# A change to a kernel

A Trainium2 kernel in Tile. Each change is traced through the code before it is run; then its result is given, and at the end why.

## The inputs

From the reference program:

~~~python
D_MODEL = 1024
BATCH = 1
SEQ = 1024
DEPTH = 2
N_MIXERS = 2
N_DIFF = (DEPTH + 1) // 2
N_GLA = DEPTH // 2
DIFF_HEADS = 8
DIFF_HEAD_DIM = 64
DIFF_V_DIM = 2 * DIFF_HEAD_DIM
DIFF_WIDTH = DIFF_HEADS * 2 * DIFF_HEAD_DIM
ROPE_THETA = 10000.0
Q_BLOCK = 128
LAMBDA_INIT_STD = 0.1
GLA_HEADS = 4
GLA_KEY_DIM = D_MODEL // 2
GLA_VAL_DIM = D_MODEL
GLA_DK = GLA_KEY_DIM // GLA_HEADS
GLA_DV = GLA_VAL_DIM // GLA_HEADS
GLA_GATE_RANK = 16
GLA_GATE_TEMP = 16.0
GLA_CHUNK = 64
D_FF = 2816
CONV_WIDTH = 3
NORM_EPS = 1e-6
kernel_name = 'hybrid_diffattn_gla_convffn'
_drawn_inputs = setup_inputs
def setup_inputs(seed: int = 0) -> dict:
    key = jax.random.key(seed)
    ks = jax.random.split(key, 20)
    f32 = jnp.float32
    def w(k, shape, fan_in):
        return jax.random.normal(k, shape, f32) * (fan_in ** -0.5)
    def gain(k, shape):
        return 1.0 + 0.01 * jax.random.normal(k, shape, f32)
    return {
        'x': jax.random.normal(ks[0], (BATCH, SEQ, D_MODEL), f32),
        'norm_mix': gain(ks[1], (DEPTH, D_MODEL)),
        'norm_ffn': gain(ks[2], (DEPTH, D_MODEL)),
        'norm_final': gain(ks[3], (D_MODEL,)),
        'diff_w_qkv': w(ks[4], (N_DIFF, D_MODEL, 3 * DIFF_WIDTH), D_MODEL),
        'diff_w_o': w(ks[5], (N_DIFF, DIFF_WIDTH, D_MODEL), DIFF_WIDTH),
        'diff_lambda': LAMBDA_INIT_STD * jax.random.normal(ks[6], (N_DIFF, 4, DIFF_HEAD_DIM), f32),
        'diff_subln': gain(ks[7], (N_DIFF, DIFF_V_DIM)),
        'gla_w_in': w(ks[8], (N_GLA, D_MODEL, 2 * GLA_KEY_DIM + 2 * GLA_VAL_DIM), D_MODEL),
        'gla_w_a1': w(ks[9], (N_GLA, D_MODEL, GLA_GATE_RANK), D_MODEL),
        'gla_w_a2': w(ks[10], (N_GLA, GLA_GATE_RANK, GLA_KEY_DIM), GLA_GATE_RANK),
        'gla_b_a': 0.1 * jax.random.normal(ks[11], (N_GLA, GLA_KEY_DIM), f32),
        'gla_norm': gain(ks[12], (N_GLA, GLA_DV)),
        'gla_w_o': w(ks[13], (N_GLA, GLA_VAL_DIM, D_MODEL), GLA_VAL_DIM),
        'ffn_w_up': w(ks[14], (DEPTH, D_MODEL, 2 * D_FF), D_MODEL),
        'ffn_conv_w': w(ks[15], (DEPTH, CONV_WIDTH, 2 * D_FF), CONV_WIDTH),
        'ffn_conv_b': 0.01 * jax.random.normal(ks[16], (DEPTH, 2 * D_FF), f32),
        'ffn_w_down': w(ks[17], (DEPTH, D_FF, D_MODEL), D_FF),
    }
def setup_inputs(seed=0):
    import zlib
    import numpy as np
    out = dict(_drawn_inputs(seed))
    spreads = {}
    factors = {'norm_mix': 3.114,
     'norm_ffn': 5.679,
     'norm_final': 35.906,
     'diff_subln': 5.497,
     'gla_norm': 64.0,
     'ffn_conv_b': 5.743,
     'gla_b_a': 2.875}
    for name, (base, spread) in spreads.items():
        noise = np.random.default_rng([zlib.crc32(name.encode()), seed]).standard_normal(out[name].shape)
        drawn = base * np.exp(spread * noise) if base else spread * noise
        out[name] = __import__('jax').numpy.asarray(drawn.astype(out[name].dtype))
    for name, factor in factors.items():
        out[name] = (out[name] * factor).astype(out[name].dtype)
    return out
~~~

## The kernel

This version passes the check below. Parts that the changes do not touch are left out, as marked.

~~~python
import math
from contextlib import ExitStack, contextmanager, nullcontext
import numpy as np
import concourse.bass as bass
import concourse.tile as tile
from concourse import mybir
from concourse._compat import with_exitstack
F32 = mybir.dt.float32
F32R = mybir.dt.float32r
I32 = mybir.dt.int32
AF = mybir.ActivationFunctionType
ALU = mybir.AluOpType
PSUM = bass.MemoryType.PSUM
DRAM = bass.MemoryType.DRAM
P = 128
D = 1024
T = 1024
NT = T // P
KT = D // P
EPS = 1e-6
HEADS = 8
ROPE_THETA = 10000.0
LAMBDA_INIT = 0.8 - 0.6 * math.exp(-0.3 * 0)
NEG = -1.0e30
GH = 4
DK = 128
DV = 256
CH = 128
NCH = T // CH
LEVELS = (64, 32, 16, 8, 4, 2, 1)
FF = 2816
NF = FF // P
UNITS = (0, 1, 1, 0, 1, 1, 1, 1)
UNITS_LAST = (1, 1, 1, 1, 1, 1, 1, 2)
UNITS_FIRST = (0, 0, 1, 1, 1, 1, 1, 1)
@with_exitstack
def trunk(ctx, tc, x, norm_mix, norm_ffn, norm_final, wqk, wv, w_o, lam_in, subln,
# ... lines 38 to 40 left out
    const = ctx.enter_context(tc.tile_pool(name="const", bufs=1))
    wpool = ctx.enter_context(tc.tile_pool(name="wpool", bufs=2))
    small = ctx.enter_context(tc.tile_pool(name="small", bufs=4))
    slots = ctx.enter_context(tc.tile_pool(name="slots", bufs=1))
    psb = ctx.enter_context(tc.tile_pool(name="psb", bufs=2, space=PSUM))
    psm = ctx.enter_context(tc.tile_pool(name="psm", bufs=4, space=PSUM))
    dram = ctx.enter_context(tc.tile_pool(name="dram", bufs=1, space=DRAM))
    ident = const.tile([P, P], F32, name="ident")
    ones_f = const.tile([P, P], F32, name="ones_f")
    nc.vector.memset(ones_f, 1.0)
    ones = const.tile([P, P], F32R, name="ones")
    nc.vector.tensor_copy(ones, ones_f)
    mhalf = const.tile([P, 1], F32, name="mhalf")
    nc.vector.memset(mhalf, -0.5)
    XH = const.tile([P, KT, T], F32R, name="XH")
    XL = const.tile([P, KT, T], F32R, name="XL")
    o_scr = dram.tile([2 * HEADS, P, T], F32, name="o_scr")
    h_scr = dram.tile([NT, P, D], F32, name="h_scr")
    r_scr = dram.tile([2, NT, P, D], F32, name="r_scr")
    g_scr = dram.tile([2, NF, P, T], F32, name="g_scr")
    def f32(ap):
        return ap.bitcast(F32)
    def slot(i, name, dt=F32, shape=None):
        return slots.tile(shape or [P, 1024], dt, name=name, tag=f"s{i}")
    class Ring:
        def __init__(self, ids, dt=F32):
            self.ids, self.n, self.dt = ids, 0, dt
        def __call__(self, name, shape=None, dt=None):
            i = self.ids[self.n % len(self.ids)]
            self.n += 1
            return slot(i, name, dt or self.dt, shape)
    def mm_ps(name):
        return psm.tile([P, 512], F32, name=name, tag="mm")
    def big_ps(name):
        return psb.tile([P, 1024], F32, name=name, tag="big")
    last_load = []
    def staged(src):
        st = wpool.tile([P, 1024], F32, name="st", tag="st", bufs=3)
        last_load.append(nc.sync.dma_start(st, src))
        return st
    order, loaded = [], []
    def prefetch(eng_lo=None):
        while len(loaded) < 2 and order and order[0] is not None:
            s = order.pop(0)
            loaded.append((s, split_w(s, eng_lo)))
    def load_w(src, eng_lo=None):
        prefetch(eng_lo)
        s, w = loaded.pop(0)
        assert str(s) == str(src), (s, src)
        return w
    def split_w(src, eng_lo=None):
        st = staged(src)
        hi, lo = (wpool.tile([P, 1024], F32R, name="w" + z, tag="w" + z, bufs=2) for z in "hl")
        nc.scalar.copy(hi, st)
        (eng_lo or nc.gpsimd).tensor_tensor(lo, st, f32(hi), op=ALU.subtract)
        return hi, lo
    def split(st, ih, il, name, eng_lo=None):
        h, lo = slot(ih, name + "h", F32R), slot(il, name + "l", F32R)
        nc.scalar.copy(h, st)
        (eng_lo or nc.gpsimd).tensor_tensor(lo, st, f32(h), op=ALU.subtract)
        return h, lo
    queue = []
    @contextmanager
    def in_order(new=False):
        with tc.issue_after(queue[-1]) if queue and not new else nullcontext():
            yield
        queue[:] = [next(i for i in reversed(nc.cur_bb.bb.instructions) if i.engine == mybir.EngineType.PE)]
    def mm3(ps, ah, al, bh, bl, first, last, **kw):
        nc.tensor.matmul(ps, lhsT=ah, rhs=bh, start=first, stop=False, **kw)
        nc.tensor.matmul(ps, lhsT=ah, rhs=bl, start=False, stop=False, **kw)
        nc.tensor.matmul(ps, lhsT=al, rhs=bh, start=False, stop=last, **kw)
    def project_T(ps, w, hf):
        wh, wl = (z.rearrange("p (k c) -> p k c", k=KT) for z in w)
        for k in range(KT):
            mm3(ps, wh[:, k, :], wl[:, k, :], XH[:, k, half(hf)], XL[:, k, half(hf)],
                k == 0, k == KT - 1)
    def project_tok(ps, w2, t):
        for k in range(KT):
            wh, wl = (z.rearrange("p (k c) -> p k c", k=4) for z in w2[k // 4])
            tok = slice(t * P, (t + 1) * P)
            mm3(ps, XH[:, k, tok], XL[:, k, tok], wh[:, k % 4, :], wl[:, k % 4, :],
                k == 0, k == KT - 1)
    def half(hf):
        return slice(512 * hf, 512 * hf + 512)
    def load_gain(src):
        return staged(src.broadcast_to([P, D]))
    def norm_rs(src, squares):
        ss = small.tile([P, 1], F32, name="ss")
        nc.scalar.activation(squares, src, AF.Square, accum_out=ss)
        ms = small.tile([P, 1], F32, name="ms")
        nc.vector.tensor_scalar(ms, ss, 1.0 / D, EPS, op0=ALU.mult, op1=ALU.add)
        rs = small.tile([P, 1], F32, name="rs")
        nc.gpsimd.tensor_tensor(rs, ms, mhalf, op=ALU.pow)
        return rs
    def norm_scale(src, hn, gain):
        rs = norm_rs(src, hn)
        nc.vector.scalar_tensor_tensor(hn, src, rs, gain, op0=ALU.mult, op1=ALU.mult)
        return hn
    def norm_halves(src, hn, gain):
        ss = small.tile([P, 2], F32, name="ss2")
# ... lines 141 to 143 left out
        ms = small.tile([P, 1], F32, name="ms")
        nc.vector.scalar_tensor_tensor(ms, ss[:, 0:1], EPS, ss[:, 1:2], op0=ALU.add, op1=ALU.add)
        rs = small.tile([P, 1], F32, name="rs")
# ... lines 147 to 151 left out
    def norm_to_X(hn, t):
        for g in range(2):
            pt = mm_ps("pt")
            for j in range(4):
                k = 4 * g + j
                nc.tensor.transpose(pt[:, j * P:(j + 1) * P], hn[:, k * P:(k + 1) * P], ident)
            pv = pt.rearrange("p (a b) -> p a b", a=4)
            dst = (slice(None), slice(4 * g, 4 * g + 4), slice(t * P, (t + 1) * P))
            nc.scalar.copy(XH[dst], pv)
            nc.vector.tensor_tensor(XL[dst], pv, f32(XH[dst]), op=ALU.subtract)
    class Blocks:
        def __init__(self, layer):
            self.tmp = TMP[layer]
            self.s = {n: [[slot(S_SLOTS[layer][n][2 * z + i], f"{n}{z}{i}", F32R, [P, 2, 512]) for i in range(2)]
                          for z in range(2)] for n in ("S2", "S3", "S4")}
        def parts(self, n):
            if n in self.s:
                return [[(2 * i, z) for i, z in enumerate(p)] for p in self.s[n]]
            d, tok = {"A11": (0, 0), "A12": (4, 0), "A22": (4, 1), "S1": (0, 1)}[n]
            return [[(0, X[:, d:d + 4, half(tok)])] for X in (XH, XL)]
        def operand(self, n, z, k):
            views = self.parts(n)[z]
            first, v = views[k // 2 if len(views) == 2 else 0]
            return v[:, k - first, :]
        def put(self, n, src, t):
            pt = mm_ps("pt")
            for k in range(4):
                nc.tensor.transpose(pt[:, k * P:(k + 1) * P], src[:, k * P:(k + 1) * P], ident)
            pv = pt.rearrange("p (a b) -> p a b", a=4)
            tok = slice(t * P, (t + 1) * P)
            for (k, hi), (_, lo) in zip(*self.parts(n)):
                ks = pv[:, k:k + hi.shape[1], :]
                nc.scalar.copy(hi[:, :, tok], ks)
                nc.vector.tensor_tensor(lo[:, :, tok], ks, f32(hi[:, :, tok]), op=ALU.subtract)
        def first_row(self, h0, t):
            for i, n in enumerate(("A11", "A12")):
                self.put(n, h0[:, half(i)], t)
        def sums(self, h0, h1, t):
            a11, a12, a21, a22 = h0[:, half(0)], h0[:, half(1)], h1[:, half(0)], h1[:, half(1)]
            s3 = slot(self.tmp, "tmp")[:, half(t % 2)]
            eng = nc.vector if t == 3 else nc.gpsimd
            nc.gpsimd.tensor_tensor(s3, a11, a21, op=ALU.subtract)
            eng.tensor_tensor(a21, a21, a22, op=ALU.add)
            eng.tensor_tensor(a11, a21, a11, op=ALU.subtract)
            nc.gpsimd.tensor_tensor(a12, a12, a11, op=ALU.subtract)
            return (("A22", a22), ("S2", a11), ("S3", s3), ("S1", a21), ("S4", a12))
        def others(self, blocks, t):
            for n, src in blocks:
                self.put(n, src, t)
    waiting = []
    def flush(lag=0):
        while len(waiting) > lag:
            norm_to_X(*waiting.pop(0))
    def split_rows(src, i):
        hl = slot(i, "hl", F32R, [P, 2, 512])
        nc.vector.tensor_copy(hl[:, 0, :], src)
        nc.vector.tensor_tensor(hl[:, 1, :], src, f32(hl[:, 0, :]), op=ALU.subtract)
        return hl
    def rstd_rows(hl, y, tmp, n):
        ss = mm_ps("ssp")
        nc.tensor.matmul(ss, lhsT=ones, rhs=hl[:, 0, :], start=True, stop=False)
        nc.tensor.matmul(ss, lhsT=ones, rhs=hl[:, 1, :], start=False, stop=True)
        nc.vector.tensor_scalar(tmp, ss, 1.0 / n, EPS, op0=ALU.mult, op1=ALU.add)
        nc.scalar.activation(y, tmp, AF.Ln)
        nc.scalar.activation(y, y, AF.Exp, scale=-0.5)
        nc.vector.scalar_tensor_tensor(tmp, tmp, -0.5, y, op0=ALU.mult, op1=ALU.mult)
        nc.vector.tensor_tensor(tmp, tmp, y, op=ALU.mult)
        nc.vector.scalar_tensor_tensor(y, tmp, 1.5, y, op0=ALU.add, op1=ALU.mult)
    def accumulate_tiles(res, ts, pairs):
        ps = [mm_ps("pacc") for _ in range(2 * len(ts))]
        for n, ((gh, gl), (wh, wl)) in enumerate(pairs):
            for i, p in enumerate(ps):
                tok, dh = slice(ts[i // 2] * P, (ts[i // 2] + 1) * P), i % 2
                mm3(p, gh[:, tok], gl[:, tok], wh[:, half(dh)], wl[:, half(dh)],
                    n == 0, n == len(pairs) - 1)
        for i, p in enumerate(ps):
            r, dh = res[ts[i // 2]], i % 2
            nc.vector.tensor_tensor(r[:, half(dh)], p, r[:, half(dh)], op=ALU.add)
    def accumulate_tile(res, t, pairs):
        for dh in range(2):
            ps = mm_ps("pacc")
            for n, ((gh, gl), (wh, wl)) in enumerate(pairs):
                tok = slice(t * P, (t + 1) * P)
                mm3(ps, gh[:, tok], gl[:, tok], wh[:, half(dh)], wl[:, half(dh)],
                    n == 0, n == len(pairs) - 1)
            nc.vector.tensor_tensor(res[t][:, half(dh)], ps, res[t][:, half(dh)], op=ALU.add)
    RES = ((0, 1, 2, 3, 20, 21, 4, 5), (0, 1, 18, 3, 4, 5, 19, 20))
    G_SLOTS = ({0: (8, 9), 1: (10, 12), 2: (11, 22), 3: (23, 24), 4: (25, 14), 5: (10, 12), 6: (13, 26), 7: (6, 7)},
               {0: (8, 9), 1: (26, 10), 2: (2, 21), 3: (27, 12), 4: (11, 13), 5: (26, 10), 6: (24, 25), 7: (22, 23)})
    W_SLOTS = ({4: (15, 16), 5: (8, 9)}, {2: (14, 15), 3: (16, 17), 5: (8, 9)})
    HN = ((2, 4, 3), (18, 19, 3))
    TMP = (5, 20)
    HN2 = ((3, 4, 5), (3, 19, 20))
    S_SLOTS = ({"S2": (14, 15, 16, 17), "S3": (18, 19, 22, 25), "S4": (11, 24, 23, 27)},
               {"S2": (14, 15, 16, 17), "S3": (6, 7, 2, 21), "S4": (12, 13, 27, 11)})
    UP_W = ((0, 20, 10, 12, 13, 26, 6), (0, 4, 26, 10, 24, 25, 22))
    UP_T = (7, 23)
    UP_C = ((8, 9, 7), (8, 9, 23))
    UP_U = ((4, 3, 5), (19, 3, 20))
    UP_R = ((1, 21), (1, 5))
    UP_R2 = ((2,), (18,))
    RES2 = ((14, 15, 16, 17, 18, 19, 22, 11), (14, 15, 16, 17, 6, 7, 2, 12))
    DOWN = (((0, 20, 10, 12), (13, 26, 6, 25), (24, 23, 27, 2), (1, 21, 8, 9)),
            ((0, 4, 26, 10), (24, 25, 22, 21), (13, 27, 11, 18), (1, 5, 8, 9)))
    class OutProjection:
        def __init__(self, layer, w_out, base, res_src):
            self.layer = layer
            self.slots, self.w_slots = G_SLOTS[layer], W_SLOTS[layer]
            self.w_out, self.base, self.res_src = w_out, base, res_src
            self.res, self.g, self.pairs = [None] * NT, {}, {}
            self.raw, self.late = {}, []
        def put(self, k, cols, y):
            if k not in self.g:
                ih, il = self.slots[k]
                self.g[k] = slot(ih, "gh", F32R), slot(il, "gl", F32R)
            gh, gl = self.g[k]
            nc.scalar.copy(gh[:, cols], y)
            nc.vector.tensor_tensor(gl[:, cols], y, f32(gh[:, cols]), op=ALU.subtract)
        def stage(self, k):
            if k not in self.g and k not in self.raw:
                self.raw[k] = [staged(o_scr[self.base + k])] + ([staged(self.w_out[k])] if k in self.w_slots else [])
        def prepare(self, ks):
            for k in ks:
                self.stage(k)
                g = self.g.get(k)
                if g is None:
                    g = split(self.raw[k].pop(0), *self.slots[k], "g", None if k == 2 else nc.vector)
                if k in self.w_slots:
                    w = split(self.raw[k].pop(0) if k in self.raw else staged(self.w_out[k]), *self.w_slots[k], "w")
                else:
                    w = load_w(self.w_out[k])
                self.pairs[k] = g, w
# ... lines 284 to 286 left out
            def load(t):
                self.res[t] = slot(RES[self.layer][t], f"res{t}")
                nc.sync.dma_start(self.res[t], self.res_src(t))
            def begin():
                with tc.issue_after(last_load[-1].ins):
                    for t in early:
                        load(t)
                self.prepare((0, 1))
            def unit(t):
                if t in late:
                    load(t)
                accumulate_tile(self.res, t, [self.pairs[0], self.pairs[1]])
                if t == early[-1]:
                    self.stage(2)
                if t == late[0]:
                    self.prepare((2,))
# ... lines 303 to 321 left out
            def tile(t):
                with in_order():
                    accumulate_tile(res, t, pairs)
                nc.sync.dma_start(r_scr[layer, t], res[t])
                return norm_rs(res[t], big_ps("squares"))
            def scale(t, rs):
                h = hn("hn")
                nc.vector.scalar_tensor_tensor(h, res[t], rs, gain, op0=ALU.mult, op1=ALU.mult)
                if t % 4 < 2:
                    res[t + 2] = slot(RES[layer][t], f"res{t + 2}")
                    nc.sync.dma_start(res[t + 2], r_scr[layer, t + 2])
                return h
# ... lines 334 to 350 left out
            def last():
                with in_order():
                    X.others(blocks, 3)
            return X, last
    class UpWeights:
        def __init__(self, layer):
            self.layer, self.raw, self.n, self.w = layer, {}, 0, {}
        def start(self):
            self.fetch(0)
            r1 = self.raw[0][0]
            self.block(0, "B11", r1[:, half(0)])
            self.block(0, "B21", r1[:, half(1)])
        def fetch(self, f):
            raw = self.raw[f] = [wpool.tile([P, 1024], F32, name="st", tag="st", bufs=3) for _ in range(3 if f else 2)]
            nc.sync.dma_start(raw[0], wup[self.layer, f])
            nc.sync.dma_start(raw[1], wup[self.layer, NF + f])
        def block(self, f, n, src):
            i, places = self.n % 11, UP_W[self.layer]
            self.n += 1
            tag = "w" + "hl"[(i - 7) % 2]
            w = (slot(places[i], f"uw{i}", F32R) if i < 7 else
                 wpool.tile([P, 1024], F32R, name=tag, tag=tag, bufs=2))
            nc.scalar.copy(w[:, half(0)], src)
            nc.gpsimd.tensor_tensor(w[:, half(1)], src, f32(w[:, half(0)]), op=ALU.subtract)
            self.w[f, n] = w
# ... lines 376 to 389 left out
        def others(self, f):
            _, r2, t = self.raw.pop(f)
            self.block(f, "T1", t[:, half(0)])
            self.block(f, "B22", r2[:, half(0)])
            self.block(f, "T4", t[:, half(1)])
    def ffn(layer, X, last_blocks, up, gain_src, after):
        cv = const.tile([P, 2 * NF, 4], F32, name="cv", tag="cv")
# ... lines 397 to 399 left out
        def product(ps, f, a, b, first):
            w = up.w.pop((f, b))
            with in_order():
                for k in range(4):
                    hi, lo = (slice(z * 512 + k * P, z * 512 + (k + 1) * P) for z in range(2))
                    mm3(ps, w[:, hi], w[:, lo], X.operand(a, 0, k), X.operand(a, 1, k),
                        first and k == 0, k == 3, skip_group_check=not first)
        U = {}
        def begin(f):
            x, y, rv = mm_ps("ps_x"), mm_ps("ps_y"), r_ring("rv")
            cg, cu = c_ring("cg"), c_ring("cu")
            product(x, f, "A11", "B11", True)
            nc.scalar.copy(rv[:, one], x)
            if f:
                third(f - 1)
            product(y, f, "A12", "B21", True)
            nc.vector.tensor_tensor(cg[:, one], y, rv[:, one], op=ALU.add)
            U[f] = x, rv, cg, cu
        def middle(f):
            x, rv, cg, cu = U[f]
            z = big_ps("ps_z")[:, one]
            U[f] += z,
            r2 = r2_ring("r2")[:, one]
            product(x, f, "S2", "T2", False)
            nc.scalar.copy(rv[:, two], x)
            product(z, f, "S3", "T3", True)
            product(x, f, "S1", "T1", False)
            nc.scalar.copy(r2, x)
            nc.vector.tensor_tensor(cu[:, two], z, r2, op=ALU.add)
        def third(f):
            x, _, _, cu, _ = U[f]
            product(x, f, "S4", "B22", False)
            nc.scalar.copy(cu[:, one], x)
# ... lines 433 to 470 left out
        def places(f):
            n = f % 6
            if n < 4:
                return [slot(i, z, F32R) for i, z in zip(DOWN[layer][n], ("gh", "gl", "wdh", "wdl"))]
            return [z[:, 2 * (n - 4) + i, :] for i in range(2) for z in (XH, XL)]
        def down(f):
            gh, gl, wh, wl = places(f)
            for hi, lo, src in ((wh, wl, wdn[layer, f]), (gh, gl, g_scr[layer, f])):
                st = staged(src)
                nc.scalar.copy(hi, st)
                nc.gpsimd.tensor_tensor(lo, st, f32(hi), op=ALU.subtract)
            pairs[f] = (gh, gl), (wh, wl)
        groups = [(0, 1), (2, 3, 4)] + [(f, f + 1) for f in range(5, NF - 3, 2)]
        assert groups[-1][-1] == NF - 4
# ... lines 485 to 504 left out
    def rope_stack_units(h, st, parts=False):
        roped, vt = [temps("qr"), temps("kr")], temps("vt")
        sh = slot(12, "sh")
        QL = slot(9 + 2 * (h % 2), "ql", F32R)
        QH = [slot(4 * (h % 2) + m, f"qh{m}", F32R) for m in range(2)]
        KS = [slot(4 * (h % 2) + 2 + m, f"ks{m}", F32R) for m in range(2)]
        vh, vl = (slot(18 + i, "v" + "hl"[i], F32R) for i in range(2))
        st[h] = QH, QL, KS, vh, vl
        W = {}
        lo, up = slice(0, 64), slice(64, 128)
        def rope(s, hf):
            ps = mm_ps("psq")
            project_T(ps, W[s], hf)
            cols = half(hf)
            nc.vector.stream_shuffle(sh[:, cols], ps, [(i + 16) % 32 for i in range(32)])
            r = roped[s][:, cols]
            nc.vector.tensor_tensor(r, ps, st["cos"][:, cols], op=ALU.mult)
            nc.gpsimd.tensor_tensor(sh[:, cols], sh[:, cols], st["sin"][:, cols], op=ALU.mult)
            nc.gpsimd.tensor_tensor(r, r, sh[:, cols], op=ALU.add)
        def dma(dst, src):
            nc.sync.dma_start(f32(dst), f32(src))
        def stack_q():
            nc.scalar.copy(QH[0], roped[0])
            nc.gpsimd.tensor_tensor(QL, roped[0], f32(QH[0]), op=ALU.subtract)
            dma(QH[1][up], QH[0][up])
            dma(QH[1][lo], QH[0][up])
            dma(QH[0][up], QH[0][lo])
        def stack_k():
            kl = slot(12, "kl", F32R)
            nc.scalar.copy(KS[0], roped[1])
            nc.gpsimd.tensor_tensor(kl, roped[1], f32(KS[0]), op=ALU.subtract)
            dma(KS[1][up], KS[0][up])
            dma(KS[1][lo], kl[up])
            dma(KS[0][up], kl[lo])
        def value(hf):
            ps = mm_ps("psv")
            project_T(ps, W[2], hf)
            nc.scalar.copy(vt[:, half(hf)], ps)
        def value_T():
            for g in range(2):
                ps = mm_ps("psw")
                for j in range(4):
                    nc.tensor.transpose(ps[:, j * P:(j + 1) * P], vt[:, (4 * g + j) * P:(4 * g + j + 1) * P], ident)
                nc.scalar.copy(vh[:, half(g)], ps)
                nc.vector.tensor_tensor(vl[:, half(g)], ps, f32(vh[:, half(g)]), op=ALU.subtract)
        def load(s):
            W[s] = load_w((wqk[2 * h], wqk[2 * h + 1], wv[h])[s], nc.vector if h == 0 else None)
        if parts:
            return load, rope, stack_q, stack_k, value, value_T
        return [lambda: (load(0), rope(0, 0)), lambda: rope(0, 1),
                lambda: (load(1), rope(1, 0), stack_q()), lambda: rope(1, 1),
                lambda: (load(2), value(0), stack_k()), lambda: value(1), value_T]
    def attention_consts(st):
        nc.scalar.preload_act_table_set("natural_log_exp_and_others")
        for name, i, src in (("cos", 20, cos_t), ("sin", 21, sin_t), ("mask", 22, causal)):
            st[name] = slot(i, name)
            nc.sync.dma_start(st[name], src)
        sub = const.tile([P, 1], F32, name="sub")
        nc.sync.dma_start(sub, subln)
        nc.vector.tensor_scalar(sub, sub, 1.0 - LAMBDA_INIT, None, op0=ALU.mult)
        lv = slot(23, "lv")[:, :256].rearrange("p (a b) -> p a b", a=4)
        nc.sync.dma_start(lv, lam_in.broadcast_to([P, 256]).rearrange("p (a b) -> p a b", a=4))
        lp = slot(24, "lp")[:, :64]
        ls = const.tile([P, 2], F32, name="ls")
        lam = const.tile([P, 1], F32, name="lam")
        for i in range(2):
            nc.vector.tensor_tensor(lp, lv[:, 2 * i, :], lv[:, 2 * i + 1, :], op=ALU.mult)
            nc.vector.tensor_reduce(ls[:, i:i + 1], lp, axis=mybir.AxisListType.X, op=ALU.add)
        nc.scalar.activation(ls, ls, AF.Exp)
        nc.vector.tensor_tensor(lam, ls[:, 0:1], ls[:, 1:2], op=ALU.subtract)
        nc.vector.tensor_scalar(lam, lam, LAMBDA_INIT, None, op0=ALU.add)
        st["sub"], st["lam"] = sub, lam
    def attention(st, proj, value_T):
        def p_place(h, i):
            a = (23, 24)[(h + i // 4 * (i + 1)) % 2]
            return a if i > 3 else (a, 25, 47 - a, a)[i]
        a_ring = Ring([14, 15, 16, 17], F32R)
        def scores(h, i):
            w = (i + 1) * P
            QH, QL, KS, _, _ = st[h]
            qt = slice(i * P, (i + 1) * P)
            rc = small.tile([P, 2], F32, name="rc")
            sums = small.tile([P, 2], F32, name="sums")
            places = (p_place(h, i),) if w <= 512 else (p_place(h, i), 25)
            s, p = [big_ps("s_ps") for _ in places], [slot(n, f"p{m}") for m, n in enumerate(places)]
            if w <= 512:
                s, p = ([z[0], z[0][:, 512:]] for z in (s, p))
            parts = ((0, w),) if w <= 512 else ((0, 256), (256, 384)) if w == 640 else ((0, 512), (512, w - 512))
            if w == 640:
                s = [z[:, 256:] for z in s]
            for m in range(2):
                for c, n in parts:
                    nc.tensor.matmul(s[m][:, c:c + n], lhsT=QH[m][:, qt], rhs=KS[m][:, c:c + n],
                                     start=True, stop=False)
            for c, n in parts:
                for m in range(2):
                    rows = slice(64 * m, 64 * m + 64)
                    nc.tensor.matmul(s[m][:, c:c + n], lhsT=QL[rows, qt], rhs=KS[m][rows, c:c + n],
                                     start=False, stop=True)
            for m in range(2):
                s_ps, pm = s[m], p[m]
                nmax = small.tile([P, 1], F32, name="nmax")
                nc.vector.tensor_tensor_reduce(
                    out=pm[:, :w], in0=s_ps[:, :w], in1=st["mask"][:, T - w:], scale=-0.125,
                    scalar=3.0e38, op0=ALU.add, op1=ALU.min, accum_out=nmax)
                nc.scalar.activation(pm[:, :w], pm[:, :w], AF.Exp, bias=nmax, scale=-1.0,
                                     accum_out=sums[:, m:m + 1])
            nc.vector.reciprocal(rc, sums)
            p1, p2 = p
            (nc.vector if i == NT - 1 else nc.gpsimd).tensor_scalar(p2[:, :w], p2[:, :w], rc[:, 1:2], st["lam"],
                                                                    op0=ALU.mult, op1=ALU.mult)
            nc.vector.scalar_tensor_tensor(p1[:, :w], p1[:, :w], rc[:, 0:1], p2[:, :w],
                                           op0=ALU.mult, op1=ALU.subtract)
            return p1
        aT = {}
        def transposes(h, i, a):
            g, b = divmod(i, 2)
            if b == 0:
                aT[h, g] = [[a_ring("a" + z, [P, 4, 256]) for z in "hl"] for _ in range(g // 2 + 1)]
            for j0 in range(0, i + 1, 4):
                n = min(4, i + 1 - j0)
                pt = mm_ps("pta")
                for j in range(j0, j0 + n):
                    nc.tensor.transpose(pt[:, (j - j0) * P:(j - j0 + 1) * P], a[:, j * P:(j + 1) * P], ident)
                pv = pt.rearrange("p (a b) -> p a b", a=4)[:, :n, :]
                ah, al = (z[:, :n, b * P:(b + 1) * P] for z in aT[h, g][j0 // 4])
                nc.scalar.copy(ah, pv)
                nc.vector.tensor_tensor(al, pv, f32(ah), op=ALU.subtract)
        oT = {}
        def values(h, g):
            if g % 2 == 0:
                oT[h] = mm_ps("oT")
            o = oT[h][:, (g % 2) * 256:(g % 2) * 256 + 256]
            vh, vl = st[h][3:]
            nj = 2 * g + 2
            for j in range(nj):
                ah, al = aT[h, g][j // 4]
                q0 = P if j == nj - 1 else 0
                js = slice(j * P, (j + 1) * P)
                mm3(o[:, q0:], vh[:, js], vl[:, js], ah[:, j % 4, q0:], al[:, j % 4, q0:],
                    j == 0, j == nj - 1)
            if g % 2 == 1:
                finish(h, g // 2)
        def finish(h, hf):
            o = oT[h]
            a = slot(13, "sq", F32, [P, 2, 512])
            nc.scalar.activation(a[:, 0, :], o, AF.Square)
            on = slot(27, "on")[:, :512]
            nc.scalar.mul(on, o, st["sub"])
            hl = split_rows(a[:, 0, :], 26)
            def rest():
                y = a[:, 1, :]
                rstd_rows(hl, y, a[:, 0, :], P)
                nc.vector.tensor_tensor(y, on, y, op=ALU.mult)
                if h == HEADS - 1:
                    proj.put(h, half(hf), y)
                else:
                    nc.sync.dma_start(o_scr[h, :, half(hf)], y)
            later.append(rest)
        pend, later = [], []
        def drain():
            while pend:
                h, i, a = pend.pop(0)
                transposes(h, i, a)
                if i % 2 == 1:
                    values(h, i // 2)
        for h in range(HEADS):
            units = rope_stack_units(h + 1, st) if h + 1 < HEADS else proj.first_units()
            next_v = units.pop() if h + 1 < HEADS else None
            for i in range(NT):
                a = scores(h, i)
                for _ in range((UNITS, UNITS_FIRST, UNITS_LAST)[0 if 0 < h < HEADS - 1 else 1 if h == 0 else 2][i]):
                    if units:
                        units.pop(0)()
                while later:
                    later.pop(0)()
                drain()
                if i == 0 and value_T is not None:
                    value_T()
                pend.append((h, i, a))
            for u in units:
                u()
                while later:
                    later.pop(0)()
            if h + 1 == HEADS:
                drain()
                proj.late = later
            value_T = next_v
    def gla(proj):
        masks = slot(23, "masks", I32, [P, len(LEVELS), P])
        st0 = wpool.tile([P, 1024], F32, name="st", tag="st", bufs=3).bitcast(I32)
        mv = st0[:, :len(LEVELS) * P].rearrange("p (a b) -> p a b", a=len(LEVELS))
        nc.sync.dma_start(mv, lvl_mask)
        nc.gpsimd.tensor_copy(masks, mv)
        gn = const.tile([P, 2], F32, name="gn")
        nc.sync.dma_start(gn, gnorm)
        ba = const.tile([P, GH], F32, name="ba")
        nc.sync.dma_start(ba, gba)
        a2s = wpool.tile([P, 1024], F32, name="st", tag="st", bufs=3)[:, :GH * DK]
        for i in range(P // 16):
            nc.sync.dma_start(a2s[16 * i:16 * i + 16], ga2)
        a2 = slot(25, "a2", F32R)[:, :GH * DK]
        nc.vector.tensor_copy(a2, a2s)
        nc.vector.tensor_tensor(a2[64:128], a2s[64:128], f32(a2[64:128]), op=ALU.subtract)
        z1 = slot(22, "z1", F32R)
        q, k, b, vs, sr, fac = {}, {}, {}, {}, {}, {}
        d_ring = Ring([8, 9, 10, 11])
        def gates():
            st = wpool.tile([P, 1024], F32, name="st", tag="st", bufs=3)
            a1f = st[:, :KT * 16].rearrange("p (k c) -> p k c", k=KT)
            nc.sync.dma_start(a1f, ga1)
            a1 = wpool.tile([P, 1024], F32R, name="wh", tag="wh", bufs=2).rearrange("p (k c) -> p k c", k=KT)
            av = a1.rearrange("p k (n z c) -> p k n z c", n=4, z=2)
            for n in range(4):
                nc.vector.tensor_copy(av[:, :, n, 0], a1f)
                nc.vector.tensor_tensor(av[:, :, n, 1], a1f, f32(av[:, :, n, 0]), op=ALU.subtract)
            for hf in range(2):
                ps = mm_ps("psz")
                for kk in range(KT):
                    nc.tensor.matmul(ps, lhsT=a1[:, kk, :], rhs=XH[:, kk, half(hf)], start=kk == 0, stop=False)
                    nc.tensor.matmul(ps, lhsT=a1[:, kk, :], rhs=XL[:, kk, half(hf)], start=False, stop=kk == KT - 1)
                z = z1[:, half(hf)]
                nc.scalar.copy(z, ps)
                for n in (32, 96):
                    nc.vector.tensor_tensor(z[n:n + 32], ps[n:n + 32], f32(z[n:n + 32]), op=ALU.subtract)
        def qk_units(hd):
            q[hd], k[hd] = slot(2 * (hd % 2), "q"), slot(2 * (hd % 2) + 1, "k")
            W = {}
            def unit(s, hf):
                if hf == 0:
                    W[s] = load_w(gqk[2 * hd + s])
                ps = mm_ps("psq")
                project_T(ps, W[s], hf)
                if s == 0:
                    nc.scalar.mul(q[hd][:, half(hf)], ps, DK ** -0.5)
                else:
                    nc.scalar.copy(k[hd][:, half(hf)], ps)
                flush()
            return [lambda s=s, hf=hf: unit(s, hf) for s in range(2) for hf in range(2)]
        def r_units(hd):
            sr[hd] = [slot((26 if hd % 2 == 0 else 6) + e, "r") for e in range(2)]
            W = {}
            def unit(e, hf):
                if hf == 0:
                    W[e] = load_w(gr[2 * hd + e])
                ps = mm_ps("psr")
                project_T(ps, W[e], hf)
                nc.scalar.copy(sr[hd][e][:, half(hf)], ps)
            return [lambda e=e, hf=hf: unit(e, hf) for e in range(2) for hf in range(2)]
        def silu(hd, behind):
            with tc.issue_after(behind):
                for e in range(2):
                    last = nc.scalar.activation(sr[hd][e], sr[hd][e], AF.Silu)
            with tc.issue_after(last.ins):
                nc.scalar.preload_act_table_set("natural_log_exp_and_others")
        def v_units(hd):
            vs[hd] = [[slot(14 + 2 * i + hf, "v" + "hl"[i], F32R, [P, 4, DV]) for hf in range(2)] for i in range(2)]
            W = []
            def unit(t):
                if t == 0:
                    W.extend(load_w(gv[2 * hd + i]) for i in range(2))
                ps = mm_ps("psv")
                project_tok(ps[:, :DV], W, t)
                vh, vl = (z[t // 4][:, t % 4, :] for z in vs[hd])
                nc.scalar.copy(vh, ps[:, :DV])
                nc.vector.tensor_tensor(vl, ps[:, :DV], f32(vh), op=ALU.subtract)
            return [lambda t=t: unit(t) for t in range(NT)]
        def decay(hd):
            b[hd] = slot(4 + hd % 2, "b")
            bb, e = b[hd], slot(12, "e")
            for hf in range(2):
                ps = mm_ps("psg")
                nc.tensor.matmul(ps, lhsT=a2[:, hd * DK:(hd + 1) * DK], rhs=z1[:, half(hf)], start=True, stop=True)
                nc.scalar.activation(e[:, half(hf)], ps, AF.Abs, bias=ba[:, hd:hd + 1])
                nc.vector.tensor_scalar(bb[:, half(hf)], ps, ba[:, hd:hd + 1], 0.0, op0=ALU.add, op1=ALU.min)
            nc.scalar.activation(e, e, AF.Exp, scale=-1.0)
            nc.scalar.activation(e, e, AF.Ln, bias=1.0)
            nc.gpsimd.tensor_tensor(e, bb, e, op=ALU.subtract)
            for c in range(0, T, CH):
                nc.vector.tensor_tensor_scan(bb[:, c:c + CH], ones_f, e[:, c:c + CH], 0.0,
                                             op0=ALU.mult, op1=ALU.add)
        def chunk(z, c):
            return z[:, c * P:(c + 1) * P]
        def level_units(hd):
            acc = slot(24, "acc")
            av = acc.rearrange("p (c i) -> p c i", c=NCH)
            qq, kk, bb = q[hd], k[hd], b[hd]
            def diagonal():
                pr, ph, pl = d_ring("pr"), d_ring("ph", None, F32R), d_ring("pl", None, F32R)
                nc.gpsimd.tensor_tensor(pr, kk, qq, op=ALU.mult)
                nc.scalar.copy(ph, pr)
                nc.vector.tensor_tensor(pl, pr, f32(ph), op=ALU.subtract)
                ps = big_ps("psl")
                for hf in range(2):
                    nc.tensor.matmul(ps[:, half(hf)], lhsT=ones, rhs=ph[:, half(hf)], start=True, stop=False)
                    nc.tensor.matmul(ps[:, half(hf)], lhsT=ones, rhs=pl[:, half(hf)], start=False, stop=True)
                nc.vector.tensor_tensor(av, ps.rearrange("p (c i) -> p c i", c=NCH),
                                        ident[:, None, :].broadcast_to([P, NCH, P]), op=ALU.mult)
            def prepare(m):
                d = d_ring("d")
                def blocks(z):
                    return z.rearrange("p (n w) -> p n w", w=2 * m)
                bv, dv = blocks(bb), blocks(d)
                mid = bv[:, :, m - 1:m].broadcast_to([P, T // (2 * m), m])
                nc.vector.tensor_tensor(dv[:, :, :m], mid, bv[:, :, :m], op=ALU.subtract)
                nc.vector.tensor_tensor(dv[:, :, m:], bv[:, :, m:], mid, op=ALU.subtract)
                nc.scalar.activation(d, d, AF.Exp, scale=1.0 / 16)
                nc.gpsimd.tensor_tensor(dv[:, :, :m], dv[:, :, :m], blocks(kk)[:, :, :m], op=ALU.mult)
                nc.vector.tensor_tensor(dv[:, :, m:], dv[:, :, m:], blocks(qq)[:, :, m:], op=ALU.mult)
                return d
            def put(n, d):
                ps = big_ps("psl")
                pv, dv = (z.rearrange("p (c i) -> p c i", c=NCH) for z in (ps, d))
                ks, qs = slice(0, P - LEVELS[n]), slice(LEVELS[n], P)
                if n > 2:
                    ks = qs = slice(0, P)
                for c in range(NCH):
                    nc.tensor.matmul(pv[ks, c, qs], lhsT=dv[:, c, ks], rhs=dv[:, c, qs], start=True, stop=True)
                if n == 0:
                    nc.vector.tensor_copy(av[ks, :, qs], pv[ks, :, qs])
                else:
                    nc.vector.copy_predicated(av[ks, :, qs], masks[ks, n:n + 1, qs].broadcast_to([ks.stop, NCH, P - qs.start]),
                                              pv[ks, :, qs])
            return av, diagonal, prepare, put
        def across(hd):
            bv = b[hd].rearrange("p (c w) -> p c w", c=NCH)
            tot = bv[:, :, CH - 1:CH]
            fac[hd] = small.tile([P, NCH, 1], F32, name="fac", tag="fac", bufs=2)
            nc.scalar.activation(fac[hd], tot, AF.Exp, scale=1.0 / 16)
            kd, qd = d_ring("kd"), d_ring("qd")
            kv = kd.rearrange("p (c w) -> p c w", c=NCH)
            nc.vector.tensor_tensor(kv, tot.broadcast_to([P, NCH, CH]), bv, op=ALU.subtract)
            nc.scalar.activation(kd, kd, AF.Exp, scale=1.0 / 16)
            last = nc.scalar.activation(qd, b[hd], AF.Exp, scale=1.0 / 16)
            nc.gpsimd.tensor_tensor(k[hd], kd, k[hd], op=ALU.mult)
            nc.vector.tensor_tensor(q[hd], qd, q[hd], op=ALU.mult)
            return last.ins
        def inside(hd, av):
            EH, EL = (slot(18 + i, "e" + "hl"[i], F32R, [P, 4, 2, P]) for i in range(2))
            O = slot(20, "odd", F32R, [P, 2, 4, P])
            for src, hi, lo in ((av[:, 0::2, :], EH[:, :, 0, :], EL[:, :, 0, :]),
                                (av[:, 1::2, :], O[:, 0], O[:, 1])):
                nc.scalar.copy(hi, src)
                nc.gpsimd.tensor_tensor(lo, src, f32(hi), op=ALU.subtract)
            return EH, EL, O
        def cross(hd, A):
            EH, EL, _ = A
            ps = mm_ps("psx")
            for B in range(4):
                nc.tensor.matmul(ps[:, B * P:(B + 1) * P], lhsT=chunk(k[hd], 2 * B), rhs=chunk(q[hd], 2 * B + 1),
                                 start=True, stop=True)
            pv = ps.rearrange("p (c i) -> p c i", c=4)
            nc.scalar.copy(EH[:, :, 1, :], pv)
            nc.vector.tensor_tensor(EL[:, :, 1, :], pv, f32(EH[:, :, 1, :]), op=ALU.subtract)
            for z, own, other in ((k[hd], 0, 1), (q[hd], 1, 0)):
                zv = z.rearrange("p (n c w) -> p n c w", n=4, c=2)[:, :, own, :]
                f = fac[hd].rearrange("p (n c) w -> p n c w", c=2)[:, :, other, :]
                nc.vector.tensor_tensor(zv, zv, f.broadcast_to([P, 4, P]), op=ALU.mult)
        def key_T(hd):
            kT = [d_ring("kt", None, F32R) for _ in range(2)]
            for c0, n in ((0, 4), (4, 2)):
                ps = mm_ps("psk")
                for c in range(n):
                    nc.tensor.transpose(chunk(ps, c), chunk(k[hd], c0 + c), ident)
                cols = slice(c0 * P, (c0 + n) * P)
                nc.scalar.copy(kT[0][:, cols], ps[:, :n * P])
                nc.vector.tensor_tensor(kT[1][:, cols], ps[:, :n * P], f32(kT[0][:, cols]), op=ALU.subtract)
            return kT
        def state(hd, B, kT, S):
            ps = mm_ps("pss")
            vh, vl = vs[hd]
            for i in range(2):
                c = 2 * B + i
                mm3(ps[:, :DV], chunk(kT[0], c), chunk(kT[1], c), vh[c // 4][:, c % 4, :], vl[c // 4][:, c % 4, :],
                    i == 0, i == 1)
            if B == 0:
                nc.vector.tensor_copy(S[:, 0, :], ps[:, :DV])
            else:
                f = small.tile([P, 1], F32, name="f")
                nc.vector.tensor_tensor(f, fac[hd][:, 2 * B, :], fac[hd][:, 2 * B + 1, :], op=ALU.mult)
                nc.vector.scalar_tensor_tensor(S[:, B, :], S[:, B - 1, :], f, ps[:, :DV], op0=ALU.mult, op1=ALU.add)
        def outputs(hd, hf, A, S):
            EH, EL, O = A
            vh, vl = vs[hd]
            o = big_ps("og")
            for e in range(2):
                es = slice(e * P, (e + 1) * P)
                for B in (2 * hf, 2 * hf + 1):
                    c = 512 * e + (B % 2) * 256
                    ov = o[:, c:c + 256]
                    v = [(z[B // 2][:, (2 * B) % 4, es], z[B // 2][:, (2 * B) % 4 + 1, es]) for z in (vh, vl)]
                    mm3(ov.rearrange("p (c i) -> p c i", c=2), v[0][0], v[1][0], EH[:, B], EL[:, B], True, False)
                    mm3(ov[:, P:], v[0][1], v[1][1], O[:, 0, B, :], O[:, 1, B, :], False, B == 0)
                    if B:
                        nc.tensor.matmul(ov, lhsT=S[:, B - 1, es], rhs=q[hd][:, B * 256:B * 256 + 256],
                                         start=False, stop=True)
            return o
        def finish(hd, hf, o):
            a = slot(11 if hd == GH - 1 and hf else 12, "sq", F32, [P, 2, 512])
            nc.scalar.activation(a, o.rearrange("p (e i) -> p e i", e=2), AF.Square)
            for e in range(2):
                r = sr[hd][e][:, half(hf)]
                nc.vector.scalar_tensor_tensor(r, o[:, half(e)], gn[:, e:e + 1], r, op0=ALU.mult, op1=ALU.mult)
            nc.gpsimd.tensor_tensor(a[:, 0, :], a[:, 0, :], a[:, 1, :], op=ALU.add)
            hl = split_rows(a[:, 0, :], 13)
            return lambda: normed(hd, hf, a, hl)
        def normed(hd, hf, a, hl):
            y = a[:, 1, :]
            rstd_rows(hl, y, a[:, 0, :], DV)
            for e in range(2):
                r = sr[hd][e][:, half(hf)]
                nc.vector.tensor_tensor(r, r, y, op=ALU.mult)
                if hd == GH - 1:
                    proj.put(2 * hd + e, half(hf), r)
                else:
                    nc.sync.dma_start(o_scr[HEADS + 2 * hd + e, :, half(hf)], r)
        def run(units, n=1):
            for _ in range(n):
                if units:
                    units.pop(0)()
        for u in qk_units(0):
            u()
        nc.scalar.preload_act_table_set("natural_log_exp_and_others")
        nxt = r_units(0) + v_units(0)
        gates()
        run(nxt, 2)
        decay(0)
        for hd in range(GH):
            av, diagonal, prepare, put = level_units(hd)
            diagonal()
            ds = []
            for n, m in enumerate(LEVELS):
                ds.append(prepare(m))
                if n >= 1:
                    put(n - 1, ds[n - 1])
                run(nxt)
            put(len(LEVELS) - 1, ds[-1])
            last = hd == GH - 1
            behind = across(hd)
            A = inside(hd, av)
            silu(hd, behind)
            run(nxt)
            cross(hd, A)
            run(nxt)
            kT = key_T(hd)
            run(nxt)
            qk = [] if last else qk_units(hd + 1)
            S = slot(21, "S", F32, [P, 3, DV])
            for B in range(3):
                if B < 2:
                    run(qk)
                state(hd, B, kT, S)
            if last:
                nxt = proj.first_units()
                run(nxt, 2)
            else:
                decay(hd + 1)
                run(qk)
                nxt = r_units(hd + 1) + v_units(hd + 1)
            rest = finish(hd, 0, outputs(hd, 0, A, S))
            run(qk or nxt, 1 if qk else 2)
            rest()
            rest = finish(hd, 1, outputs(hd, 1, A, S))
            run(nxt, 4 if last else 2)
            rest()
            if last:
                run(nxt, NT)
    for h in range(HEADS):
        order += [wqk[2 * h], wqk[2 * h + 1], wv[h]]
    for layer, w_out in enumerate((w_o, g_o)):
        order += [w_out[k] for k in ((0, 1, 2, 3, 6, 7), (0, 1, 4, 6, 7))[layer]] + [None]
        if layer == 0:
            order += [gqk[0], gqk[1]]
            for hd in range(GH):
                order += [gr[2 * hd], gr[2 * hd + 1]]
                order += [gv[2 * hd], gv[2 * hd + 1]]
                order += [gqk[2 * hd + 2], gqk[2 * hd + 3]] if hd + 1 < GH else []
    st = {}
    x_ring, h_ring = Ring([14, 15, 16, 17, 0, 1, 2, 3]), Ring([4, 5, 6, 7])
    xts = []
    for t in range(NT):
        xts.append(x_ring("xt"))
        nc.sync.dma_start(xts[t], x[t * P:(t + 1) * P, :])
        if t == 0:
            nc.sync.dma_start(ident, ident_in)
            gain = load_gain(norm_mix[0:1, :])
        if t == 3:
            prefetch(nc.vector)
    attention_consts(st)
    load, rope, stack_q, stack_k, value, value_T = rope_stack_units(0, st, True)
    for t in range(NT):
        norm_to_X(norm_scale(xts[t], h_ring("hn0"), gain), t)
        if t == 3:
            load(0)
            rope(0, 0)
        if t == 5:
            load(1)
            rope(1, 0)
    rope(0, 1)
    rope(1, 1)
    stack_q()
    load(2)
    value(0)
    stack_k()
    value(1)
    proj = OutProjection(0, w_o, 0, lambda t: x[t * P:(t + 1) * P, :])
    attention(st, proj, value_T)
    up = UpWeights(0)
    X, last_blocks = proj.rest(norm_ffn[0:1, :], up)
    def keep(t, hn, res):
        nc.sync.dma_start(h_scr[t], res[t])
        waiting.append((hn, t))
    ffn(0, X, last_blocks, up, norm_mix[1:2, :], keep)
    proj2 = OutProjection(1, g_o, HEADS, lambda t: h_scr[t])
    gla(proj2)
    up = UpWeights(1)
    X, last_blocks = proj2.rest(norm_ffn[1:2, :], up)
    def store(t, hn, res):
        for cols in (half(0), half(1)) if t == NT - 1 else (slice(0, D),):
            nc.sync.dma_start(out[t * P:(t + 1) * P, cols], hn[:, cols])
    ffn(1, X, last_blocks, up, norm_final, store)
def _constants():
    f4 = np.float32
    pos = np.arange(64)
    quad, r = pos // 32, pos % 32
    freq = 16 * quad + r % 16
    inv = (1.0 / (ROPE_THETA ** (np.arange(0, 64, 2, dtype=np.float64) / 64))).astype(f4)
    ang = (np.arange(T, dtype=f4)[None, :] * inv[freq][:, None]).astype(np.float64)
    sign = np.where(r < 16, -1.0, 1.0)[:, None]
    cos = np.tile(np.cos(ang), (2, 1)).astype(f4)
    sin = np.tile(np.sin(ang) * sign, (2, 1)).astype(f4)
    causal = np.zeros((P, T), f4)
    causal[:, T - P:] = np.where(np.arange(P)[None, :] <= np.arange(P)[:, None], 0.0, NEG)
    j, i = np.arange(P)[:, None], np.arange(P)[None, :]
    masks = np.zeros((P, len(LEVELS), P), np.int32)
    for n, m in enumerate(LEVELS):
        masks[:, n, :] = (j // (2 * m) == i // (2 * m)) & (j % (2 * m) < m) & (i % (2 * m) >= m)
    return cos, sin, causal, masks, np.eye(P, dtype=f4)
def _stationary(w):
    n = w.shape[1] // P
    return np.ascontiguousarray(w.reshape(KT, P, n, P).transpose(2, 1, 0, 3)).reshape(n, P, KT * P)
def _units(w):
    s = _stationary(w)
    s[NF:] = np.concatenate([s[NF:, :, 512:], s[NF:, :, :512]], axis=2)
    return s
def _moving(w):
    n = w.shape[1] // 256
    return np.ascontiguousarray(w.reshape(2, 4, P, n, 256).transpose(3, 0, 2, 1, 4)).reshape(2 * n, P, 1024)
def _rope_order():
    pos = np.arange(64)
    quad, r = pos // 32, pos % 32
    one = np.where(r < 16, 16 * quad + r, 32 + 16 * quad + r - 16)
    return np.concatenate([one, 64 + one])
def _layout(a):
    order = _rope_order()
    wq = a["diff_w_qkv"][0]
    qk = _stationary(wq[:, :2048]).reshape(2, HEADS, P, KT, P)[..., order]
    qk = np.ascontiguousarray(qk.transpose(1, 0, 2, 3, 4)).reshape(2 * HEADS, P, 1024)
    wi = a["gla_w_in"][0]
    gqk = _stationary(wi[:, :1024]).reshape(2, GH, P, 1024)
    gqk = np.ascontiguousarray(gqk.transpose(1, 0, 2, 3)).reshape(2 * GH, P, 1024)
    cw = np.concatenate([a["ffn_conv_w"], a["ffn_conv_b"][:, None, :]], axis=1)
    cw = cw.reshape(2, 4, 2 * NF, P).transpose(0, 3, 2, 1)
    cos, sin, causal, masks, eye = _constants()
    return {
        "x": a["x"][0], "norm_mix": a["norm_mix"], "norm_ffn": a["norm_ffn"],
        "norm_final": a["norm_final"][None, :],
        "wqk": qk, "wv": _stationary(wq[:, 2048:]),
        "w_o": a["diff_w_o"][0].reshape(HEADS, P, D),
        "lam": a["diff_lambda"].reshape(1, 256),
        "subln": a["diff_subln"].reshape(P, 1),
        "gqk": gqk, "gv": _moving(wi[:, 1024:2048]), "gr": _stationary(wi[:, 2048:]),
        "ga1": a["gla_w_a1"][0].reshape(KT, P, 16).transpose(1, 0, 2),
        "ga2": a["gla_w_a2"][0], "gba": a["gla_b_a"].reshape(GH, DK).T,
        "gnorm": a["gla_norm"].reshape(2, P).T,
        "g_o": a["gla_w_o"][0].reshape(HEADS, P, D),
        "wup": np.stack([_units(w) for w in a["ffn_w_up"]]),
        "conv": cw, "wdn": a["ffn_w_down"].reshape(2, NF, P, D),
        "cos": cos, "sin": sin, "causal": causal, "masks": masks, "eye": eye,
    }
def kernel(**inputs):
    import concourse.bacc as _bacc
    from concourse.bass_utils import run_bass_kernel_spmd as _run
    nc = _bacc.Bacc("TRN2", target_bir_lowering=False, num_devices=1)
    arrays, args = {}, []
    for name, a in _layout({k: np.asarray(v) for k, v in inputs.items()}).items():
        a = np.ascontiguousarray(a)
        arrays[f"in_{name}_dram"] = a
        args.append(nc.dram_tensor(f"in_{name}_dram", a.shape, mybir.dt.from_np(a.dtype), kind="ExternalInput").ap())
    args.append(nc.dram_tensor("out_0_dram", (T, D), F32, kind="ExternalOutput").ap())
    with tile.TileContext(nc, schedule_with_timeline_sim=True) as tc:
        trunk(tc, *args)
    r = _run(nc, [arrays], core_ids=[0])
    return r.results[0]["out_0_dram"].reshape(1, T, D)
~~~

## The check

Each version is built for the chip and then run in the instruction-level simulator with its race detector on. The run must end, and the outputs must be finite and agree with the reference within bounds. A version can fail by a data race, a semaphore race, a deadlock, NaN or inf, wrong values, a read of memory that it has not written, or a refusal by the build. The simulator fills memory that was never written with NaN and refuses most reads of bytes that still belong to an earlier tile. Tile gives a tile its slot at its first write; tiles of one tag take their slots in the order in which the code first writes them, while other ready work may be reordered; a deadlock over slots is found when the kernel is built.

## Change 1, to the kernel above

~~~diff
--- before.py
+++ after.py
@@ -922,13 +922,15 @@
             for _ in range(n):
                 if units:
                     units.pop(0)()
-        for u in qk_units(0):
-            u()
+        qk = qk_units(0)
+        run(qk)
         nc.scalar.preload_act_table_set("natural_log_exp_and_others")
+        gates()
+        run(qk)
+        decay(0)
+        run(qk, 2)
         nxt = r_units(0) + v_units(0)
-        gates()
         run(nxt, 2)
-        decay(0)
         for hd in range(GH):
             av, diagonal, prepare, put = level_units(hd)
             diagonal()
~~~

### Trace

1. The diff has one hunk, in `gla`.
 - `for u in qk_units(0): u()` becomes `qk = qk_units(0)` plus `run(qk)`. Units touch slots s0/s1, load tag `st`, weight tags `wh`/`wl`, and PSUM tag `mm`.
 - `gates()` moves up to directly after unit 0. It touches tag `st`, tag `wh` (tile `a1`), two `mm` banks, and z1 in s22.
 - Unit 1 follows, then `decay(0)` (s4, s12, two `mm` banks), then units 2 and 3 through `run(qk, 2)`.
 - `nxt = r_units(0) + v_units(0)` and `run(nxt, 2)` come after that.

2. Does the host-side order still hold? `[lambda s=s, hf=hf: unit(s, hf) for s in range(2) for hf in range(2)]` gives (0,0), (0,1), (1,0), (1,1), and `run` pops from the front. The loads are gqk[0] in unit 0, gqk[1] in unit 2, then gr[0]. The `order` list holds `gqk[0], gqk[1]`, then `gr[0], gr[1]`, so `assert str(s) == str(src)` is satisfied.

3. Is XH complete when `gates` reads both halves? Unit (0,0) ends in `flush()`, which with lag 0 empties `waiting` through `norm_to_X`. That call now precedes `gates` in the code, so every token tile is written under XH/XL before the gate matmuls. This closes on `while len(waiting) > lag`.

4. Does `decay(0)` find its inputs? z1 is written in `gates` by `nc.scalar.copy(z, ps)` and the two subtractions; a2 and ba are written earlier. `decay` reads neither q nor k, so units 2 and 3 may follow it. `across` and `level_units` read k[0] only after all four units.

5. Who holds tag `wh` when `gates` asks for a buffer? Unit (0,0) calls `load_w(gqk[0])`, which runs `prefetch` before popping. The loop `while len(loaded) < 2 and order and order[0] is not None` leaves gqk[0] and gqk[1] both split, whether an earlier call started them or this one does. Each `split_w` writes one `wh` and one `wl` tile, with `bufs=2`. Both `wh` buffers are therefore held, by gqk[0].hi and gqk[1].hi. The pop removes a list entry, not the tile.

6. Who frees them? gqk[0].hi is read by unit (0,0) and again by unit (0,1), because `W[s]` is loaded only when `hf == 0`. gqk[1].hi is read in units (1,0) and (1,1). A tile is released after all its accessors, so neither buffer is free until after unit (0,1) at the earliest.

7. What does `gates` need? `a1 = wpool.tile([P, 1024], F32R, name="wh", tag="wh", bufs=2)` is the third `wh` tile. Its first write is `nc.vector.tensor_copy(av[:, :, n, 0], a1f)`, which needs a released buffer. By step 6 the earliest release follows the matmuls of unit (0,1), which now stands after `gates` in the code.

8. Could the scheduler run unit (0,1) ahead of `gates` as ready work? Its output is `mm_ps("psq")`, tag `mm` of 4 banks. `gates` has two tiles of the same tag, `mm_ps("psz")`, first written by `nc.tensor.matmul(ps, lhsT=a1[:, kk, :], ...)`. Tiles of one tag are first written in code order, so psq of unit (0,1) cannot be first written before both psz tiles. The number of free banks does not matter, since the order itself binds.

9. The circle, written out: psz waits for a1; a1 waits for the `wh` buffer of gqk[0].hi; that waits for the matmuls of unit (0,1); those waits for psq to be first written; psq comes after psz in tag `mm`. The route through gqk[1].hi is longer but the same, as psq of units (1,0) and (1,1) also follows psz.

10. How did the old order avoid it? All four units preceded `gates`. `load_w(gqk[1])` also prefetched gr[0] into gqk[0]'s buffer, and a1 took gqk[1]'s buffer after unit (1,1). Every accessor stood before a1, so no cycle existed.

11. Remaining places. The `st` tag has 3 buffers; a1f's readers are the vector copies of step 7 and the subtractions that follow them, which write a1 too, so it is held only by the same circle. Operands and shapes are unaltered, and the `mm` tiles of `decay` come after unit (0,1) in the tag order.

12. Weighing: the only fault found is the slot cycle of step 9. It does not depend on timing, and it involves no omitted line, since both weight tiles are necessarily live after the first `load_w`. The forecast is a deadlock over slots, reported when the kernel is built, before any value is computed.

Verdict before the run: it deadlocks (chance of passing: 3 in 100).

### Result

The version deadlocked.

~~~text
DeadlockException: Deadlock detected!
Tile wh_10695 (needed by I-10696, InstTensorCopy from kernel.py::719) is waiting for a slot of tag 'wh' (without tag= or offset=, a tile's tag is its name) of pool 'wpool' (bufs=2); all of that tag's slots are held by wh_10273, wh_10279.
Tile st_10932 (needed by I-10933, InstDMACopy from kernel.py::79) is waiting for a slot of tag 'st' (without tag= or offset=, a tile's tag is its name) of pool 'wpool' (bufs=3); all of that tag's slots are held by st_10693, st_10791, st_10855.
If the tiles on a line above must be live at the same time, raise bufs= for their tag or give some of them another tag.
  line 1097, in kernel: with tile.TileContext(nc, schedule_with_timeline_sim=True) as tc:
~~~

## Trying a fix

Step 9 found this fault. `wh_10695` is `a1`, first written by the `tensor_copy` in `gates`; `wh_10273` and `wh_10279` fit the high parts of `gqk[0]` and `gqk[1]`. The `st` line is likely a consequence. A repair must place `a1` outside `wh`.

~~~diff
--- before.py
+++ after.py
@@ -714,5 +714,5 @@
             a1f = st[:, :KT * 16].rearrange("p (k c) -> p k c", k=KT)
             nc.sync.dma_start(a1f, ga1)
-            a1 = wpool.tile([P, 1024], F32R, name="wh", tag="wh", bufs=2).rearrange("p (k c) -> p k c", k=KT)
+            a1 = slot(24, "a1", F32R).rearrange("p (k c) -> p k c", k=KT)
             av = a1.rearrange("p k (n z c) -> p k n z c", n=4, z=2)
             for n in range(4):
~~~

Slot s24 is next used in `gla` by `acc`, after `gates`, and its earlier holders are last used before `gates`, so `a1` waits for nothing behind it. Then `gr[0]` waits only for `gqk[0]` and `gr[1]` only for `gqk[1]`, both read earlier in the code. The size is the usual 1024 words, so no space is added. The remaining risk is a use of s24 in left-out lines of `ffn`, or a second cycle hidden so far; both look unlikely. Chance of passing: 88 in 100.

The patched version passed the check.

The run confirms that moving `a1` out of `wh` cures the slot deadlock and that no second fault was hidden behind it; the patched version was not run on a chip. The early `gates()` and `decay(0)` stay. Given up is a little freedom in s24: `acc` in `level_units` now waits for the last read of `a1`. That s24 is free of left-out users in the way was a guess, which the run bears out. "A repair must place `a1` outside `wh`" is too strict: the message also offers a larger `bufs` for the tag, which was not tried here, and calling `gates()` after the four units, as before, avoids the circle too.

## Why change 1 failed

The rule that decides the case is in the statement of the check: tiles of one tag are first written in code order. It puts psq of unit (0,1) behind both psz tiles of tag `mm`, whatever banks are free. Before the change all four units preceded `gates()`, so every reader of gqk[1].hi stood ahead of `a1`, which took that buffer.

On a chip. The build stops while the instructions are being ordered, so no program exists and nothing reaches a chip.

The trace in hindsight. The forecast was right, by the real cause. Steps 5 to 9 decided it: two `wh` holders, a third request, and the `mm` order that bars unit (0,1). The patched version, which changes only where `a1` lives, passed. Step 10's "Every accessor stood before a1" is too wide: in the old order gr[0].hi sat in the other `wh` buffer, and its readers in `r_units` came after `gates`. What held is that all readers of gqk[0].hi and gqk[1].hi came before. Step 11 followed only a1f in `st`; the message lists three holders, and that line went away with the same patch.

To carry over. When a block that takes a tile from a prefetched ring is moved between the users of that ring, count the tiles already live, and check whether their remaining readers must wait for the moved block, directly or by another route such as the order of another tag.
